# A change to a kernel

A Trainium2 kernel in raw Bass. Each change is traced through the code before it is run; then its result is given, and at the end why.

## The inputs

From the reference program:

~~~python
D_MODEL = 1024
BATCH = 1
SEQ = 512
DEPTH = 1
DEC_BATCH = 8
DEC_SEQ = 4
PAST_LEN = 2048
PAGE_SIZE = 128
ATTN_HEADS = 8
ATTN_KV_HEADS = 2
GROUP = ATTN_HEADS // ATTN_KV_HEADS
HEAD_DIM = 64
ATTN_WIDTH = ATTN_HEADS * HEAD_DIM
KV_WIDTH = ATTN_KV_HEADS * HEAD_DIM
WINDOW = 128
ROPE_THETA = 10000.0
GLA_HEADS = 4
GLA_KEY_WIDTH = D_MODEL // 2
GLA_VALUE_WIDTH = D_MODEL
GLA_DK = GLA_KEY_WIDTH // GLA_HEADS
GLA_DV = GLA_VALUE_WIDTH // GLA_HEADS
GLA_GATE_RANK = 16
GLA_GATE_NORMALIZER = 16.0
GLA_CHUNK = 16
N_GROUPS = 4
EXPERTS_PER_GROUP = 8
N_EXPERTS = N_GROUPS * EXPERTS_PER_GROUP
TOP_K_IN_GROUP = 2
EXPERT_FF = 256
EPS = 1e-6
IN_PROJ_WIDTH = ATTN_WIDTH + 2 * KV_WIDTH + 2 * GLA_KEY_WIDTH + 2 * GLA_VALUE_WIDTH + GLA_GATE_RANK + 2 * D_MODEL
kernel_name = 'hybrid_swa_gla_hmoe_step'
_drawn_inputs = setup_inputs
def setup_inputs(seed: int = 0) -> dict:
    key = jax.random.key(seed)
    ks = jax.random.split(key, 24)
    f32 = jnp.float32
    L = DEPTH
    def nrm(k, shape, scale):
        return jax.random.normal(k, shape, f32) * scale
    return {
        'x_prompt': nrm(ks[0], (BATCH, SEQ, D_MODEL), 1.0),
        'x_sample': nrm(ks[1], (DEC_BATCH, DEC_SEQ, D_MODEL), 1.0),
        'cache_win_k': nrm(ks[2], (L, DEC_BATCH, WINDOW, ATTN_KV_HEADS, HEAD_DIM), 1.0),
        'cache_win_v': nrm(ks[3], (L, DEC_BATCH, WINDOW, ATTN_KV_HEADS, HEAD_DIM), 1.0),
        'state_gla': nrm(ks[4], (L, DEC_BATCH, GLA_HEADS, GLA_DK, GLA_DV), 0.5),
        'norm_mix': 1.0 + nrm(ks[5], (L, D_MODEL), 0.02),
        'w_in': nrm(ks[6], (L, D_MODEL, IN_PROJ_WIDTH), D_MODEL ** -0.5),
        'w_gla_f2': nrm(ks[7], (L, GLA_GATE_RANK, GLA_KEY_WIDTH), GLA_GATE_RANK ** -0.5),
        'b_gla_f': nrm(ks[8], (L, GLA_KEY_WIDTH), 0.1),
        'gla_norm': 1.0 + nrm(ks[9], (L, GLA_DV), 0.02),
        'attn_sinks': nrm(ks[10], (L, ATTN_HEADS), 0.5),
        'w_proj_attn': nrm(ks[11], (L, ATTN_WIDTH, D_MODEL), ATTN_WIDTH ** -0.5),
        'w_proj_gla': nrm(ks[12], (L, GLA_VALUE_WIDTH, D_MODEL), GLA_VALUE_WIDTH ** -0.5),
        'w_out': nrm(ks[13], (L, D_MODEL, D_MODEL), D_MODEL ** -0.5),
        'norm_ffn': 1.0 + nrm(ks[14], (L, D_MODEL), 0.02),
        'w_router_group': nrm(ks[15], (L, D_MODEL, N_GROUPS), D_MODEL ** -0.5),
        'b_router_group': nrm(ks[16], (L, N_GROUPS), 0.01),
        'w_router_expert': nrm(ks[17], (L, D_MODEL, N_EXPERTS), D_MODEL ** -0.5),
        'b_router_expert': nrm(ks[18], (L, N_EXPERTS), 0.01),
        'w_exp_gate': nrm(ks[19], (L, N_EXPERTS, D_MODEL, EXPERT_FF), D_MODEL ** -0.5),
        'w_exp_up': nrm(ks[20], (L, N_EXPERTS, D_MODEL, EXPERT_FF), D_MODEL ** -0.5),
        'w_exp_down': nrm(ks[21], (L, N_EXPERTS, EXPERT_FF, D_MODEL), EXPERT_FF ** -0.5),
        'norm_final': 1.0 + nrm(ks[22], (D_MODEL,), 0.02),
    }
def setup_inputs(seed=0):
    import zlib
    import numpy as np
    out = dict(_drawn_inputs(seed))
    spreads = {}
    factors = {'gla_norm': 3.848,
     'attn_sinks': 8.0,
     'b_router_group': 14.817,
     'b_router_expert': 3.118,
     'norm_final': 7.961}
    for name, (base, spread) in spreads.items():
        noise = np.random.default_rng([zlib.crc32(name.encode()), seed]).standard_normal(out[name].shape)
        drawn = base * np.exp(spread * noise) if base else spread * noise
        out[name] = __import__('jax').numpy.asarray(drawn.astype(out[name].dtype))
    for name, factor in factors.items():
        out[name] = (out[name] * factor).astype(out[name].dtype)
    return out
~~~

## The kernel

This version passes the check below. Parts that the changes do not touch are left out, as marked.

~~~python
import concourse.bass as bass
from concourse import mybir
from contextlib import ExitStack
import numpy as np
D, NTOK, NPROMPT, NB = 1024, 544, 512, 5
KC = D // 128
AH, KVH, HD, M4 = 8, 2, 64, 4
GH, DK, DV = 4, 128, 256
DB, DS, WIN = 8, 4, 128
NE, NG, EPG, FF = 32, 4, 8, 256
EPS = 1e-6
HALF = NTOK // 2
# ... lines 13 to 24 left out
def shape_constants():
# ... lines 26 to 53 left out
    parts["steps"] = np.broadcast_to(CAP * np.arange(1, 9), (128, 8))
# ... lines 55 to 65 left out
    for n, a in ((n, parts[n]) for n in order):
        where[n] = (at, a.shape[1])
        at += a.shape[1]
        cols.append(a.astype(f))
# ... lines 70 to 78 left out
def decoder_step(nc, a, o):
# ... lines 80 to 99 left out
    LA = at("gla_log_decay", [128, GH, NTOK], F, D0 + 34816)
# ... lines 101 to 114 left out
    QT = at("attn_qT", [128, M4, NTOK], F, D0 + 58880)
# ... lines 116 to 122 left out
    ZT = at("decay_tmp", [128, GH, NTOK], F, D0 + 77056)
    SS = at("s_scores", [128, 2, 160], F, D0 + 85760)
# ... lines 125 to 149 left out
    WGU = [at(f"expert_gate_up_{b}", [128, 2, 2, KC, FF], F, off) for b, off in enumerate((D0, D0 + 49152, H0))]
    WDN = [at(f"expert_down_{b}", [128, 2, 2, D], F, off) for b, off in enumerate((D0 + 32768, W1))]
# ... lines 152 to 186 left out
    V4 = at("s_gla_v", [128, 2, 128], F, E0 + 1536)
# ... lines 188 to 237 left out
    ICS = [late(f"scatter_column_{u}", [128, 1], I) for u in range(2)]
    assert late_used[0] <= W0, late_used[0] - W0
    assert used[0] <= 229344, used[0]
    ident = cst("ident")
    h2_d = nc.dram_tensor("h2_scratch", [NTOK, D], F, kind="Internal").ap()
    tok_d = nc.dram_tensor("token_out_scratch", [2 * NTOK, D], F, kind="Internal").ap()
    win = a["w_in"][0]
    xp, xs = a["x_prompt"][0], a["x_sample"].rearrange("b t d -> (b t) d")
    def rows(bl):
        return 128 if bl < 4 else 32
    def xrows(bl):
        return xp[bl * 128:(bl + 1) * 128, :] if bl < 4 else xs
    def slot(u):
        return (u + 1) % 2
    def raw(u):
        return RAW[:, slot(u), :]
    KIND = {}
    for h in range(2):
        KIND[h] = ("q", 0, h)
        for g in range(2):
            KIND[7 + 2 * g + h] = ("v", g, h)
            KIND[18 + 2 * g + h] = ("r", g, h)
            KIND[31 + 2 * g + h] = ("out", g, h)
    KIND[2] = ("kv", 0)
    for j in range(4):
        KIND[3 + j] = ("qkg", j)
    for j in range(KC):
        KIND[11 + j if j < 7 else 22] = ("gate", j)
        KIND[23 + j] = ("proj", j)
    V_UNIT = 7
    R_UNIT = 18
    OUT_UNIT = 31
    NU = 35
    def by_rows(u):
        return KIND[u][0] in ("q", "kv", "v", "r", "out")
    def halves(u):
        return KIND[u][0] in ("q", "v", "r", "out")
    def gives_result(u):
        return not (halves(u) and KIND[u][2] == 0)
    def order(u):
        return ORDER if by_rows(u) else range({"qkg": 2, "gate": 4, "proj": 1}[KIND[u][0]])
    def unit_loads(u):
        kind, j = KIND[u][0], KIND[u][1]
        if halves(u):
            src = a["w_out"][0] if kind == "out" else win
            c0 = 512 * j + {"q": COLS["q"], "v": COLS["vg"], "r": COLS["rg"], "out": 0}[kind]
            half = KIND[u][2]
            return [(raw(u).rearrange("p (k n) -> p k n", n=512),
                     src[half * 512:(half + 1) * 512, c0:c0 + 512].rearrange("(k p) n -> p k n", p=128))]
        if kind == "kv":
            return [(raw(u).rearrange("p (k n) -> p k n", n=256), win[:, 512:768].rearrange("(k p) n -> p k n", p=128))]
        if kind == "qkg":
            c = COLS["qg"] + 256 * j
            return [(raw(u).rearrange("p (k n) -> p k n", n=256), win[:, c:c + 256].rearrange("(k p) n -> p k n", p=128))]
        if kind == "gate":
            dst = raw(u).rearrange("p (k g n) -> p k g n", k=KC, g=2)
            return [(dst[:, :, g, :], win[:, c + 128 * j:c + 128 * j + 128].rearrange("(k p) n -> p k n", p=128))
                    for g, c in ((0, COLS["ga"]), (1, COLS["gb"]))]
        dst = raw(u)[:, 0:1536].rearrange("p (k n) -> p k n", n=128)
        pa, pg = a["w_proj_attn"][0], a["w_proj_gla"][0]
        out = [(dst[64 * g:64 * g + 64, 0:4, :],
                pa[256 * g:256 * g + 256, 128 * j:128 * j + 128].rearrange("(m d) n -> d m n", d=64)) for g in range(2)]
        return out + [(dst[:, 4:12, :], pg[:, 128 * j:128 * j + 128].rearrange("(k p) n -> p k n", p=128))]
    def unit_size(u):
        return 1536 if KIND[u][0] == "proj" else 2048
    unit_full = []
    total = [0, 0]
    for u in range(NU):
        total[slot(u)] += 16 * len(unit_loads(u))
        unit_full.append(total[slot(u)])
    side = {}
    def slots(us):
        return [(u, i) for u in us for i in range(len(order(u)))]
    side[(2, 1)] = [("T", 4), ("CT", 0)]
    side[(2, 2)] = [("T", 0)]
    side[(2, 3)] = [("T", 1), ("CT", 1)]
    side[(2, 4)] = [("T", 2), ("F", 0), ("T", 3)]
    bslots, cslots, dslots = slots(range(3, V_UNIT)), slots(range(V_UNIT, 11)), slots(range(11, R_UNIT))
    side[bslots[0]] = [("SQ", 0), ("Z", 0)]
    side[bslots[1]] = [("SN", 0), ("ST", 0), ("Z", 1)]
    side[bslots[2]] = [("SV", 0), ("Z", 2), ("SW", 0)]
# ... lines 319 to 329 stand in the diff
    for n in range(4):
        for st in range(5):
            side[dslots[5 * n + st]] = [("G", n, st)]
    side[dslots[14]].append(("SP", 0))
    side[dslots[20]] = [("SA", 0), ("OR", 0)]
# ... lines 335 to 342 stand in the diff
            side[(after, i + 1) if i < NB - 1 else (after + 1, 0)] = [("GT", g, bl)]
    side[(NU - 1, 2)] = [("XT", 0)]
    side[(NU - 1, 3)] = [("XT", 1), ("LG", 0), ("XT", 2), ("LG", 1)]
    side[(NU - 1, 4)] = [("XT", 4), ("LG", 2), ("XT", 3), ("LG", 4), ("LG", 3)]
    def side_steps(u, i):
        return side.get((u, i), [])
    kw = dict
    with ExitStack() as ctx:
        BANKS = ctx.enter_context(nc.psum_tensor("bank", [128, 8, 512], F))
        P = [BANKS[:, i, :] for i in range(8)]
        def sem(name):
            return ctx.enter_context(nc.semaphore(name))
        ident_in, tables_in, params_in, norm_in = (sem(n) for n in ("ident_in", "tables_in", "params_in", "norm_in"))
        x_in = [sem(f"x_in{i}") for i in range(NB)]
        rope_in, cache_in = sem("rope_in"), sem("cache_in")
        raw_in = [sem("raw_in0"), sem("raw_in1")]
        hi_done, lo_done = sem("hi_done"), sem("lo_done")
        memset_done = sem("memset_done")
        squares, variance, root, h_rows = sem("squares"), sem("variance"), sem("root"), sem("h_rows")
        h_turned, h_hi, h_lo = sem("h_turned"), sem("h_hi"), sem("h_lo")
        main_mm = sem("main_mm")
        q_roped, k_roped, v_copied = sem("q_roped"), sem("k_roped"), sem("v_copied")
        f_mm, low_out, z_mm, z_out, z_abs, decay_ready = (
            sem(n) for n in ("f_mm", "low_out", "z_mm", "z_out", "z_abs", "decay_ready"))
        qg_out, vg_out, r_silu = (sem(n) for n in ("qg_out", "vg_out", "r_silu"))
        qk_turned, qk_out, ck_turned, ck_out = (sem(n) for n in ("qk_turned", "qk_out", "ck_turned", "ck_out"))
        dve_step = sem("dve_step")
        sq_mm, s_exp, s_norm, s_exp_in = (sem(n) for n in ("sq_mm", "s_exp", "s_norm", "s_exp_in"))
        sp_turned, sp_out, sv_mm, at_hi, at_lo = (sem(n) for n in ("sp_turned", "sp_out", "sv_mm", "at_hi", "at_lo"))
        sc_out = sem("sc_out")
        qs_mm, qs_max, qs_exp, qs_norm, qs_turned, pt_out, qv_mm = (
            sem(n) for n in ("qs_mm", "qs_max", "qs_exp", "qs_norm", "qs_turned", "pt_out", "qv_mm"))
        kv_stored, win_stored = sem("kv_stored"), sem("win_stored")
        (k_arg, k_exp, kq_ready, b_arg, b_exp, b_ready) = (sem(n) for n in ("k_arg", "k_exp", "kq_ready", "b_arg", "b_exp", "b_ready"))
        (ga_mm, ga_out, gk_turned, gk_out, gat_turned, gat_out, gd_mm, go_out, gu_out) = (
            sem(n) for n in ("ga_mm", "ga_out", "gk_turned", "gk_out", "gat_turned", "gat_out", "gd_mm", "go_out", "gu_out"))
        pstate_stored = sem("pstate_stored")
        s_arg, s_exps, s_ready = sem("s_arg"), sem("s_exps"), sem("s_ready")
        sa_mm, sa_out, sk_turned, sk_out = (sem(n) for n in ("sa_mm", "sa_out", "sk_turned", "sk_out"))
        so_mm, so_out, skm_ready, su_mm, su_out = (sem(n) for n in ("so_mm", "so_out", "skm_ready", "su_mm", "su_out"))
        state_in = [sem("state_in0"), sem("state_in1")]
        state_stored = [sem("state_stored0"), sem("state_stored1")]
        o_squares = sem("o_squares")
        g_rows, g_turned, gt_hi, gt_lo = (sem(n) for n in ("g_rows", "g_turned", "gt_hi", "gt_lo"))
        h4_out, y4_out, y4_in, s_masked, ss_mm = (sem(n) for n in ("h4_out", "y4_out", "y4_in", "s_masked", "ss_mm"))
        sg_out, m_read, m_sum, mt_hi, mt_lo = (sem(n) for n in ("sg_out", "m_read", "m_sum", "mt_hi", "mt_lo"))
        x2_in, x2_out = sem("x2_in"), sem("x2_out")
        router_scaled, xt_turned, x2t_a, x2t_v = (sem(n) for n in ("router_scaled", "xt_turned", "x2t_a", "x2t_v"))
        h2_stored, lg_mm, lg_out, half_sums = (sem(n) for n in ("h2_stored", "lg_mm", "lg_out", "half_sums"))
        l_exp_in, l_exp, sel_ready, rank_mm, rank_read = (
            sem(n) for n in ("l_exp_in", "l_exp", "sel_ready", "rank_mm", "rank_read"))
        digits_ready, rows_hot, table_mm, rows_ready = (
            sem(n) for n in ("digits_ready", "rows_hot", "table_mm", "rows_ready"))
        over_hot, over_mm, over_ready, iters_ready = (sem(n) for n in ("over_hot", "over_mm", "over_ready", "iters_ready"))
        gate_up_in = [sem(f"gate_up_in{b}") for b in range(3)]
        down_in = [sem("down_in0"), sem("down_in1")]
        gathered = [sem("gathered0"), sem("gathered1")]
        scattered = [sem("scattered0"), sem("scattered1")]
        xg_turned, xt_out_a, xt_out_v = (sem(n) for n in ("xg_turned", "xt_out_a", "xt_out_v"))
        gu_done, silu_done, act_done, act_turned, actt_out, dn_done, y_out_a, y_out_v = (
            sem(n) for n in ("gu_done", "silu_done", "act_done", "act_turned", "actt_out", "dn_done", "y_out_a", "y_out_v"))
        columns = sem("columns")
        pool_passed = sem("pool_passed")
        out_rows, x3_ready = sem("out_rows"), sem("x3_ready")
        out_stored = sem("out_stored")
        STEP, count = {}, 0
        for u in range(NU):
            for s in order(u):
                count += 1
                STEP[(u, s)] = count
        def unit_done(u):
            return STEP[(u, order(u)[-1])]
        def s_values(x, g):
            return (AT[64 * g:64 * g + 64, x, :, NPROMPT:NTOK].rearrange("p m (b t) -> p b m t", t=DS),
                    P[6][64 * g:64 * g + 64, 256:512].rearrange("p (b g m t) -> p g b m t", b=DB, g=2, m=M4)[:, g])
        def h_bank(bl, q):
            return P[5 + (2 * POS[bl] + q) % 3]
        def turned_half(dst, t, g, bl, e):
            r = rows(bl)
            out = dst[:, 4 * g:4 * g + 4, 128 * bl:128 * bl + r].rearrange("p (a e) t -> p e a t", e=2)
# ... lines 423 to 429 left out
        def _(sp):
# ... lines 431 to 457 left out
            def load_gate_up(b, experts):
                for half, e in enumerate(experts):
                    for m, name in enumerate(("w_exp_gate", "w_exp_up")):
                        sp.dma_start(WGU[b][:, half, m, :, :].rearrange("p k n -> p (k n)"),
                                     expert_rows(name, e).rearrange("(p k) n -> p (k n)", k=KC)).then_inc(gate_up_in[b], 16)
            def load_down(b, experts):
                for half, e in enumerate(experts):
# ... lines 465 to 508 left out
        def _(pool):
# ... lines 510 to 557 left out
            for i, bl in enumerate(NORM_ORDER):
# ... lines 559 to 615 left out
        def _(pe):
            mm = nc.tensor.matmul
            HTv = HT[:]
            def three(out, stat, mov, ks, first, last):
                for n, k in enumerate(ks):
                    for m, (x, y) in enumerate(((0, 0), (1, 0), (0, 1))):
# ... lines 622 to 630 left out
            def sample_step(stat, chunks, ks0, ks, first, last):
                for n, k in enumerate(ks):
                    for c, chunk in enumerate(chunks):
# ... lines 634 to 751 left out
            def side_pe(step):
# ... lines 753 to 800 left out
                elif kind == "ST":
                    pe.wait_ge(s_norm, 1)
                    for bh in range(2):
                        nc.tensor.transpose(P[5][:, 128 * bh:128 * bh + 128], SS[:, bh, 0:128], ident)
                        ins = nc.tensor.transpose(P[6][0:32, 128 * bh:128 * bh + 128], SS[:, bh, 128:160], ident)
# ... lines 806 to 821 left out
                elif kind == "QS":
# ... lines 823 to 830 left out
                    for m in range(2):
                        for g in range(2):
                            ins = mm(P[5 + g][:, 256 * m + 256 - kn:256 * m + 256],
                                     QT[64 * g:64 * g + 64, 2 * mh + m, 128 * bl:128 * bl + 128], KT[64 * g:64 * g + 64, k0:k0 + kn],
                                     start=True, stop=True)
                    ins.then_inc(qs_mm, 1)
                elif kind == "QT":
# ... lines 838 to 844 left out
                elif kind == "QV":
# ... lines 846 to 916 left out
                elif kind == "SO":
# ... lines 918 to 920 left out
                    for c in range(4):
                        mm(P[(7, 4)[n]][32 * c:32 * c + 32, 0:128], AMT4[32 * c:32 * c + 32, n, :], V4[32 * c:32 * c + 32, n, :],
# ... lines 923 to 929 left out
                elif kind == "SU":
# ... lines 931 to 935 left out
                    for b in range(4):
                        for c in range(4):
                            ins = mm(P[4 + c][:, 128 * b:128 * b + 128], SKM[32 * c:32 * c + 32, (2 * g + q) % 3, b, :], V4[32 * c:32 * c + 32, g, :],
                                     start=True, stop=True, tile_position=(32 * c, 0))
                    ins.then_inc(su_mm, 1)
                elif kind == "SS":
# ... lines 942 to 985 left out
            def run_units(us):
                for u in us:
                    for i, s in enumerate(order(u)):
# ... lines 989 to 1077 left out
        def _(act):
# ... lines 1079 to 1114 left out
            def main(u, s):
# ... lines 1116 to 1130 left out
                elif kind == "v":
                    if s == 4:
                        act.wait_ge(decay_ready, 1)
                        A(V4[:, j, :], P[4][:, 0:128], ACT.Copy).then_inc(vg_out, 1)
# ... lines 1135 to 1168 left out
            def side_act(step):
                kind, n = step[0], step[1]
                if kind == "T":
                    r = rows(n)
                    act.wait_ge(qk_turned, POS[n] + 1)
                    A(QT[:, :, 128 * n:128 * n + r], P[5][:, 0:M4 * r].rearrange("p (m t) -> p m t", m=4), ACT.Copy,
                      scale=float(HD) ** -0.5).then_inc(qk_out, 1)
                    A(KT[:, 128 * n:128 * n + r], P[6][:, 0:r], ACT.Copy).then_inc(qk_out, 1)
                    if n == 4:
                        act.wait_ge(qk_out, 2)
                        for g in range(2):
                            gr = slice(64 * g, 64 * g + 64)
                            ins = A(SQT[gr, :, g, :].rearrange("p b (m t) -> p b m t", m=4),
                                    QT[gr, :, NPROMPT:NTOK].rearrange("p m (b t) -> p b m t", t=DS), ACT.Copy)
# ... lines 1183 to 1191 left out
                elif kind == "ZA":
                    act.wait_ge(z_out, GH)
                    A(ZT[:], LA[:], ACT.Abs).then_inc(z_abs, 1)
                    act.wait_ge(z_abs, 1)
                    A(ZT[:], ZT[:], ACT.Exp, scale=-1.0).then_inc(z_abs, 1)
                elif kind == "ZL":
                    act.wait_ge(z_abs, 2)
                    A(ZT[:], ZT[:], ACT.Ln, bias=1.0).then_inc(z_abs, 1)
                elif kind == "SQ":
                    act.wait_ge(s_exp_in, 1)
                    for bh in range(2):
                        A(SS[:, bh, :], SS[:, bh, :], ACT.Exp, bias=SNM[:, bh:bh + 1], accum_out=SSM[:, bh:bh + 1])
# ... lines 1204 to 1217 left out
                elif kind == "QE":
# ... lines 1219 to 1224 left out
                elif kind == "QT":
# ... lines 1226 to 1231 left out
                elif kind == "QV":
# ... lines 1233 to 1259 left out
                elif kind == "SP":
                    act.wait_ge(s_arg, 1)
                    A(SQB[:], LA[:, :, NPROMPT:NTOK], ACT.Exp, scale=1.0 / 16)
                    A(SKT[:], LA[:, :, NPROMPT:NTOK], ACT.Exp, scale=-1.0 / 16)
                    A(SEBL[:], LA[:, :, NPROMPT + DS - 1:NTOK:DS], ACT.Exp, scale=1.0 / 16)
# ... lines 1265 to 1276 left out
                elif kind == "SS":
# ... lines 1278 to 1302 left out
            def exp_b(c):
# ... lines 1304 to 1307 left out
                A(QB[:], LA[:, :, 128 * c:128 * c + 128], ACT.Exp, scale=1.0 / 16)
                A(EBL[:], LA[:, :, 128 * c + 127], ACT.Exp, scale=1.0 / 16)
                A(KH[:], KH[:], ACT.Exp, scale=1.0 / 16).then_inc(b_exp, 1)
            def run_units(us):
                for u in us:
                    side_first = V_UNIT <= u < R_UNIT
                    for i, s in enumerate(order(u)):
                        steps = side_steps(u, i)
                        ahead = steps if side_first else [step for step in steps if step[0] == "QE"]
# ... lines 1317 to 1319 left out
                        for step in steps:
# ... lines 1321 to 1363 left out
        def _(dve):
            V = nc.vector
            chain = [0]
            def link(ins):
                chain[0] += 1
                ins.then_inc(dve_step, 1)
                dve.wait_ge(dve_step, chain[0])
# ... lines 1371 to 1376 left out
            def split_lo(u):
                dve.wait_ge(hi_done, u + 1)
                n = unit_size(u)
                V.tensor_tensor(WS[:, slot(u), 1, 0:n], RAW[:, slot(u), 0:n], WS[:, slot(u), 0, 0:n].bitcast(F), ALU.subtract).then_inc(lo_done, 1)
# ... lines 1381 to 1386 left out
            def ht_lo(bl):
                n = rows(bl)
                for q in range(2):
                    dve.wait_ge(h_hi, 2 * POS[bl] + q + 1)
                    part = HT[:, :, 4 * q:4 * q + 4, 128 * bl:128 * bl + n]
                    V.tensor_tensor(part[:, 1], h_bank(bl, q)[:].rearrange("p (k n) -> p k n", k=4)[:, :, 0:n],
                                    part[:, 0].bitcast(F), ALU.subtract).then_inc(h_lo, 1)
# ... lines 1394 to 1420 left out
            def main(u, s):
                if not gives_result(u):
                    return
                kind, j = KIND[u][0], KIND[u][1]
                n = rows(s)
                if kind in ("q", "kv"):
                    dve.wait_ge(main_mm, STEP[(u, s)])
                if kind == "q":
                    if s == 4:
                        dve.wait_ge(rope_in, 16)
                        rotate(4, 2, P[4][:, 0:128], QK[:, 4, 0:128].rearrange("p (h d) -> p h d", d=64)).then_inc(q_roped, 1)
                    else:
                        rotate(s, AH, P[s][:], QK[:, s, 0:512].rearrange("p (m g d) -> p g m d", m=4, g=2)).then_inc(q_roped, 1)
                    dve.wait_ge(q_roped, POS[s] + 1)
                elif kind == "kv":
                    rotate(s, KVH, P[s][0:n, 0:128], QK[0:n, s, 512:640].rearrange("p (h d) -> p h d", d=64)).then_inc(k_roped, 1)
                    dve.wait_ge(k_roped, POS[s] + 1)
                elif kind == "r":
                    dve.wait_ge(r_silu, NB * j + POS[s] + 1)
                    if s == 4:
                        dve.wait_ge(so_out, 2)
                        V.scalar_tensor_tensor(out=O4[:, j, :], in0=O4[:, j, :], scalar=ORS[:, 4, j:j + 1], in1=P[4][:, 0:128],
                                               op0=ALU.mult, op1=ALU.mult).then_inc(g_rows, 1)
                    else:
                        for e in range(2):
                            h = 2 * j + e
                            o_h = VG[:, s, 256 * h:256 * h + 256]
                            ins = V.scalar_tensor_tensor(out=o_h, in0=o_h, scalar=ORS[:, s, h:h + 1], in1=P[s][:, 256 * e:256 * e + 256],
                                                         op0=ALU.mult, op1=ALU.mult)
                        ins.then_inc(g_rows, 1)
                elif kind == "proj":
                    dve.wait_ge(main_mm, STEP[(u, s)])
                    dve.wait_ge(sg_out, 4 * KC)
                    if j:
                        dve.wait_ge(mt_hi, j)
                        dve.wait_ge(mt_lo, 2 * j)
                    b0 = 4 if j % 2 == 0 else 0
                    for br in range(2):
                        for hf in range(2):
                            ins = V.scalar_tensor_tensor(out=MTMP[:, br, HALF * hf:HALF * hf + HALF],
                                                         in0=SG[:, j, br, HALF * hf:HALF * hf + HALF], scalar=1.0,
                                                         in1=P[b0 + 2 * br + hf][:, 0:HALF], op0=ALU.add, op1=ALU.mult)
                        ins.then_inc(m_read, 1)
                    dve.wait_ge(m_read, 2 * j + 2)
                    V.tensor_tensor(MTMP[:, 0, :], MTMP[:, 0, :], MTMP[:, 1, :], ALU.add).then_inc(m_sum, 1)
                    dve.wait_ge(m_sum, j + 1)
                    dve.wait_ge(mt_hi, j + 1)
                    V.scalar_tensor_tensor(out=MT[1][:, j, :], in0=MTMP[:, 0, :], scalar=0.5, in1=MT[0][:, j, :].bitcast(F),
                                           op0=ALU.mult, op1=ALU.subtract).then_inc(mt_lo, 2)
                elif kind == "out":
                    if s == 4:
                        if j == 0:
                            dve.wait_ge(x2_in, 16 * NB)
                        else:
                            dve.wait_ge(squares, 2 * NB)
                            V.tensor_scalar(SSB[:], SSH[:, 0, :], 1.0 / D, EPS, ALU.mult, ALU.add).then_inc(half_sums, 1)
                        return
                    dve.wait_ge(main_mm, STEP[(u, s)])
                    x = X2[:, s, 512 * j:512 * j + 512]
                    V.tensor_tensor(x, x, P[s][:], ALU.add).then_inc(x2_out, 1)
                    if s == 2:
                        dve.wait_ge(y4_in, 64 * (j + 1))
                        x = X2[0:32, 4, 512 * j:512 * j + 512]
                        V.tensor_tensor(x, x, Y4R[:, 512 * j:512 * j + 512], ALU.add).then_inc(x2_out, 1)
                    if j and s == 0:
                        link(V.memset(LG[:, 4, :], 0.0))
                    if j and s in (1, 2):
                        inverse_root(s - 1)
                        normed_rows(s - 1)
            def inverse_root(bl):
                n = rows(bl)
                dve.wait_ge(root, NB + 2 + NORM_ORDER.index(bl) + 1)
                link(V.reciprocal(RST[0:n, bl:bl + 1], RST[0:n, bl:bl + 1]))
            def normed_rows(bl):
                n = rows(bl)
                dve.wait_ge(norm_in, 32)
                V.scalar_tensor_tensor(out=H2[0:n, bl, :], in0=X2[0:n, bl, :], scalar=RST[0:n, bl:bl + 1],
                                       in1=NFFN[0:n, :], op0=ALU.mult, op1=ALU.mult).then_inc(h_rows, 1)
            def side_dve(step):
                kind, n = step[0], step[1]
                if kind == "Z":
                    dve.wait_ge(z_mm, n + 1)
                    for hf in range(2):
                        ins = V.tensor_scalar(LA[:, n, HALF * hf:HALF * hf + HALF], P[(7, 4)[hf]][:, 0:HALF],
                                              BG[:, n:n + 1], None, ALU.add)
                    ins.then_inc(z_out, 1)
                elif kind == "ZS":
                    if n == 0:
                        dve.wait_ge(z_abs, 3)
                        link(V.scalar_tensor_tensor(out=ZT[:], in0=LA[:], scalar=0.0, in1=ZT[:], op0=ALU.min, op1=ALU.subtract))
                    for h in (2 * n, 2 * n + 1):
                        ins = V.tensor_tensor_scan(out=LA[:, h, :], data0=cst("scan"), data1=ZT[:, h, :], initial=0.0,
                                                   op0=ALU.mult, op1=ALU.add)
                    if n:
                        ins.then_inc(decay_ready, 1)
                elif kind == "SQ":
                    dve.wait_ge(tables_in, 16)
                    dve.wait_ge(sq_mm, 1)
                    ps = P[5][:, 0:320].rearrange("p (b k) -> p b k", b=2)
                    V.tensor_tensor(SS[:, :, 0:128], ps[:, :, 0:128], cst("s_old").unsqueeze(1).to_broadcast([128, 2, 128]), ALU.add)
                    link(V.tensor_tensor(SS[:, :, 128:160], ps[:, :, 128:160], cst("s_new").rearrange("p (b k) -> p b k", b=2), ALU.add))
                    link(V.tensor_reduce(SMX[:], SS[:], axis=AX.X, op=ALU.max))
                    sk = SINKS[:].to_broadcast([128, 2])
                    link(V.tensor_tensor(SMX[:], SMX[:], sk, ALU.max))
                    V.tensor_tensor(SSK[:], sk, SMX[:], ALU.subtract)
                    V.tensor_scalar(SNM[:], SMX[:], -1.0, None, ALU.mult).then_inc(s_exp_in, 1)
                elif kind == "SN":
                    dve.wait_ge(s_exp, 1)
                    link(V.tensor_tensor(SSM[:], SSM[:], SSK[:], ALU.add))
                    link(V.reciprocal(SSM[:], SSM[:]))
                    V.tensor_tensor(SS[:], SS[:], SSM[:].unsqueeze(2).to_broadcast([128, 2, 160]), ALU.mult).then_inc(s_norm, 1)
                elif kind == "SW":
                    dve.wait_ge(at_hi, 1)
                    for g in range(2):
                        lo, src = s_values(1, g)
                        ins = V.tensor_tensor(lo, src, s_values(0, g)[0].bitcast(F), ALU.subtract)
                    ins.then_inc(at_lo, 1)
                elif kind == "QS":
                    w, mh = n % 2, n % 2
                    k0 = 0 if n >= 2 else 128
                    dve.wait_ge(qs_mm, n + 1)
                    if n == 0:
                        dve.wait_ge(kv_stored, 16 * (2 + 2 * DB))
                    if n >= 2:
                        dve.wait_ge(qs_turned, n - 1)
                    for q in range(2):
                        ins = V.tensor_tensor(SC[:, w, 2 * q:2 * q + 2, k0:256],
                                              P[5 + q][:].rearrange("p (m k) -> p m k", m=2)[:, :, k0:256],
                                              cst("window")[:, k0:256].unsqueeze(1).to_broadcast([128, 2, 256 - k0]), ALU.add)
                    ins.then_inc(sc_out, 1)
                    dve.wait_ge(sc_out, n + 1)
                    link(V.tensor_reduce(MX[:, w, :], SC[:, w, :, k0:256], axis=AX.X, op=ALU.max))
                    sk = SINK[:].rearrange("p (g m) -> p g m", g=2)[:, :, 2 * mh:2 * mh + 2]
                    mx, esk = (t[:, w, :].rearrange("p (g m) -> p g m", g=2) for t in (MX, ESK))
                    link(V.tensor_tensor(mx, mx, sk, ALU.max))
                    V.tensor_tensor(esk, sk, mx, ALU.subtract)
                    V.tensor_scalar(NMX[:, w, :], MX[:, w, :], -1.0, None, ALU.mult).then_inc(qs_max, 1)
                elif kind == "QN":
                    w = n % 2
                    k0 = 0 if n >= 2 else 128
                    dve.wait_ge(qs_exp, n + 1)
                    link(V.tensor_tensor(DEN[:, w, :], SUM[:, w, :], ESK[:, w, :], ALU.add))
                    link(V.reciprocal(DEN[:, w, :], DEN[:, w, :]))
                    V.tensor_tensor(SC[:, w, :, k0:256], SC[:, w, :, k0:256],
                                    DEN[:, w, :].unsqueeze(2).to_broadcast([128, 4, 256 - k0]), ALU.mult).then_inc(qs_norm, 1)
                elif kind == "QV":
                    bl, mh = n // 2, n % 2
                    dve.wait_ge(at_hi, n + 2)
                    V.tensor_tensor(AT[:, 1, 2 * mh:2 * mh + 2, 128 * bl:128 * bl + 128],
                                    P[7][:, 0:256].rearrange("p (m t) -> p m t", m=2),
                                    AT[:, 0, 2 * mh:2 * mh + 2, 128 * bl:128 * bl + 128].bitcast(F), ALU.subtract).then_inc(at_lo, 1)
                elif kind == "GP":
                    dve.wait_ge(qg_out, 16)
                    dve.wait_ge(decay_ready, 1)
                    dve.wait_ge(qv_mm, 8)
                    link(V.memset(AM[:], 0.0))
                    decays_arg(0)
                    to_end_arg(0)
                    decays_use(0)
                    to_end_use(0)
                elif kind == "G":
                    st = step[2]
                    if st == 0:
                        dve.wait_ge(ga_mm, n + 1)
                        if n:
                            dve.wait_ge(gat_turned, n)
                        for i in range(4):
                            w = 32 * (i + 1)
                            pr = slice(32 * i, 32 * i + 32)
                            ins = V.tensor_tensor(AM[pr, :, 0:w], P[5][pr, :].rearrange("p (h s) -> p h s", h=GH)[:, :, 0:w],
                                                  cst("causal")[pr, 0:w].unsqueeze(1).to_broadcast([32, GH, w]), ALU.mult)
                        ins.then_inc(ga_out, 1)
                    elif st == 1:
# ... lines 1594 to 1612 left out
                elif kind == "SP":
                    b4 = LA[:, :, NPROMPT:NTOK].rearrange("p h (b t) -> p h b t", t=DS)
                    V.tensor_tensor(SKH[:].rearrange("p h (b t) -> p h b t", t=DS), b4[:, :, :, DS - 1:DS].to_broadcast([128, GH, DB, DS]),
                                    b4, ALU.subtract).then_inc(s_arg, 1)
# ... lines 1617 to 1660 left out
                elif kind == "SU":
# ... lines 1662 to 1672 left out
                elif kind == "SS":
                    dve.wait_ge(ss_mm, 1)
                    o_rstd(slice(4, 5), slice(0, 2), P[7][:, 0:2].unsqueeze(1), NB + 2)
                elif kind == "GT":
# ... lines 1677 to 1679 left out
                    for e in range(2):
                        out, turned = turned_half(GT[:, 1], t, g, bl, e)
                        upper = turned_half(GT[:, 0], t, g, bl, e)[0]
                        ins = V.scalar_tensor_tensor(out=out, in0=turned, scalar=GNC[:, e:e + 1], in1=upper.bitcast(F),
                                                     op0=ALU.mult, op1=ALU.subtract)
# ... lines 1685 to 1698 left out
            def k_ref(c, i):
                return LA[:, :, 128 * c + 32 * i + 15]
            def decays_arg(c):
                if c:
                    dve.wait_ge(ga_mm, c)
                b = LA[:, :, 128 * c:128 * c + 128]
                for i in range(4):
                    w = 32 * (i + 1)
                    kd = KD[:, KOFF[i] * GH:(KOFF[i] + w) * GH].rearrange("p (h w) -> p h w", h=GH)
                    V.tensor_tensor(kd, k_ref(c, i).unsqueeze(2).to_broadcast([128, GH, w]), b[:, :, 0:w], ALU.subtract)
                bq = b.rearrange("p h (i t) -> p h i t", i=4)
                V.tensor_tensor(QD[:].rearrange("p h (i t) -> p h i t", i=4), bq,
                                bq[:, :, :, 15:16].to_broadcast([128, GH, 4, 32]), ALU.subtract).then_inc(k_arg, 1)
# ... lines 1712 to 1718 left out
            def to_end_arg(c):
                if c:
                    dve.wait_ge(gk_turned, c)
                b = LA[:, :, 128 * c:128 * c + 128]
                V.tensor_tensor(KH[:], b[:, :, 127:128].to_broadcast([128, GH, 128]), b, ALU.subtract).then_inc(b_arg, 1)
# ... lines 1724 to 1727 left out
            def run_units(us):
                for u in us:
                    for i, s in enumerate(order(u)):
# ... lines 1731 to 1755 left out
            V.tensor_tensor(RG[2][:], lg, per_token(R1["gmax"], NG), ALU.subtract).then_inc(l_exp_in, 1)
# ... lines 1757 to 1762 left out
            V.tensor_tensor(R1["d"][:], R1["v2"][:], R1["v1"][:], ALU.subtract).then_inc(l_exp_in, 1)
# ... lines 1764 to 1785 left out
            V.tensor_tensor(RANK[:], ranks, per_expert(cst("half_row")), ALU.subtract).then_inc(rank_read, 1)
# ... lines 1787 to 1805 left out
            def over_tiles():
                cmp = CMP[:].rearrange("p (e s) -> p e s", s=8)
                link(V.tensor_tensor(cmp, RE1["count"][:].unsqueeze(2).to_broadcast([128, NE, 8]),
                                     cst("steps").unsqueeze(1).to_broadcast([128, NE, 8]), ALU.is_gt))
# ... lines 1810 to 1812 left out
                link(V.tensor_tensor(RE1["start"][:], RE1["cum"][:], RE1["tiles"][:], ALU.subtract))
# ... lines 1814 to 1816 left out
            def over_places():
                cmp2 = CMP[:, 0:2 * NB * 8].rearrange("p (j s) -> p j s", s=8)
                link(V.tensor_tensor(cmp2, R2["rank"][:].unsqueeze(2).to_broadcast([128, 2 * NB, 8]),
                                     cst("steps").unsqueeze(1).to_broadcast([128, 2 * NB, 8]), ALU.is_ge))
# ... lines 1821 to 1925 left out
~~~

## The check

Each version is built for the chip and then run in the instruction-level simulator with its race detector on. The run must end, and the outputs must be finite and agree with the reference within bounds. A version can fail by a data race, a semaphore race, a deadlock, NaN or inf, wrong values, a read of memory that it has not written, or a refusal by the build. The simulator fills memory that was never written with NaN and refuses most reads of bytes that still belong to an earlier tile.

## Change 1, to the kernel above

~~~diff
--- before.py
+++ after.py
@@ -319,11 +319,13 @@
     side[bslots[3]] = [("QS", 0), ("Z", 3)]
     side[bslots[4]] = [("QE", 0), ("QN", 0), ("QS", 1), ("ZA", 0)]
     side[bslots[5]] = [("QE", 1), ("QN", 1), ("QT", 0), ("ZL", 0)]
-    side[bslots[6]] = [("QV", 0), ("QS", 2), ("ZS", 0)]
-    side[bslots[7]] = [("QE", 2), ("QN", 2), ("QT", 1), ("ZS", 1)]
-    for i, steps in enumerate(("V1 S3", "E3 N3 T2", "V2 S4", "E4 N4 T3", "V3 S5", "E5 N5 T4", "V4 S6", "E6 N6 T5", "V5 S7", "E7 N7 T6",
+    side[bslots[6]] = [("QV", 0), ("QS", 2)]
+    side[bslots[7]] = [("QE", 2), ("QN", 2), ("QT", 1)]
+    for i, steps in enumerate(("V1 S3", "T2 E3 N3", "V2 S4", "T3 E4 N4", "V3 S5", "T4 E5 N5", "V4 S6", "T5 E6 N6", "V5 S7", "T6 E7 N7",
                                "V6", "T7", "V7")):
         side[cslots[i]] = [("Q" + step[0], int(step[1])) for step in steps.split()]
+    side[cslots[10]].append(("ZS", 0))
+    side[cslots[12]].append(("ZS", 1))
     side[cslots[14]] = [("GP", 0)]
     HI_SLOT = {V_UNIT + 1: 1}
     LO_SLOT = {5: 0, 6: 0, V_UNIT: 0, V_UNIT + 1: 1, V_UNIT + 2: 0, V_UNIT + 3: 0}
@@ -335,8 +337,8 @@
     for g in range(2):
         side[dslots[21 + g]] = [("SO", g)]
         for q in range(2):
-            side[dslots[23 + 2 * g + q]] = [("SU", g, q)]
-    side[dslots[27]] = [("SS", 0)]
+            side[dslots[(23, 25, 26, 27)[2 * g + q]]] = [("SU", g, q)]
+    side[(R_UNIT, 0)] = [("SS", 0)]
     for g in range(2):
         after = R_UNIT + 2 * g + 1
         for i, bl in enumerate(ORDER):
~~~

### Trace

1. The diff, in order.
- Hunk 1a: `("ZS", 0)` leaves `bslots[6]` and `("ZS", 1)` leaves `bslots[7]`. They touch ZT, LA, z_abs and decay_ready.
- Hunk 1b: in the `cslots` list the odd entries become `T.. E.. N..` instead of `E.. N.. T..`. This touches SC, banks 5 and 6, qs_exp, qs_norm and qs_turned.
- Hunk 1c: ZS 0 is appended to `cslots[10]` and ZS 1 to `cslots[12]`.
- Hunk 2a: SU goes from dslots 23, 24, 25, 26 to 23, 25, 26, 27 (banks 4 to 7, SKM).
- Hunk 2b: SS goes from `dslots[27]` to `(R_UNIT, 0)` (P[7], ORS).

2. Slot numbers. `bslots = slots(range(3, V_UNIT))` covers units 3 to 6 of kind qkg, two steps each: 8 slots. `cslots` covers units 7 to 10. KIND gives 7 = ("v",0,0), 8 = ("v",0,1), 9 = ("v",1,0), 10 = ("v",1,1). Each goes by rows with five steps, so there are 20 slots. Unit 7 is slots 0–4, unit 8 is 5–9 and unit 9 is 10–14. So `cslots[10]` is unit 9, i=0, and `cslots[12]` is unit 9, i=2. ZS moves from before unit 7 into unit 9.

3. Who needs ZS? The DVE code has `if n: ins.then_inc(decay_ready, 1)`, so only ZS 1 raises decay_ready, once. Two printed waits use it. GP at `cslots[14]` has `dve.wait_ge(decay_ready, 1)`, which comes after slot 12 on the same queue, so it is met. The other is in ACT's `main`, kind "v": `if s == 4: act.wait_ge(decay_ready, 1)`, then `A(V4[:, j, :], P[4][:, 0:128], ACT.Copy)`.

4. Which slot holds that ACT wait? `gives_result` excludes half 0, so the first v unit with a result is unit 8 (j=0). The definition of ORDER is left out. `side[(2, 1)] = [("T", 4), ...]` and then T 0, T 1, T 2 suggest that it starts with 4, which would give `cslots[5]`. Wherever 4 stands in ORDER, the wait lies in slots 5 to 9.

5. Question: can DVE reach slot 12 while ACT stands at that wait? In ACT's `run_units`, `side_first = V_UNIT <= u < R_UNIT` is true for unit 8, so `ahead = steps`: the slot's own side steps come before main, and later slots' steps come after it. The Trainium skill's PSUM page calls the ScalarE and VectorE queues strict FIFO, so nothing behind a blocked wait gets past it.

6. Run with 4 first. ACT at slot 5 does QT 4, QE 5, then main (8,4), and blocks at decay_ready 0. DVE does QN 5 at slot 5 and reaches slot 6, "V4 S6". QV 4 there has `dve.wait_ge(at_hi, 6)`. ACT's QV body is left out, but the AT high half comes from P[7], which GpSimd cannot read, and the raising side is not in the printed DVE QV. Independently, slot 7 holds E6 N6: DVE's QN 6 has `dve.wait_ge(qs_exp, 7)`, and QE 6 is an ACT side step of slot 7, behind the blocked main. DVE therefore cannot reach slot 12.

7. Run with 4 last, as the most lenient case. ACT blocks at slot 9 after its QT 6 and QE 7. DVE reaches slot 10, "V6" then ZS 0: QV 6 has `dve.wait_ge(at_hi, 8)`. Its ACT step stands in slot 10, after main (8,4). ZS 1 at slot 12 stays out of reach here too, so the cycle does not hang on ORDER: ACT waits for decay_ready from DVE, and DVE waits for ACT's later attention steps.

8. Could the old placement have avoided this? ZS 1 was at `bslots[7]`, in unit 6, ahead of every v unit. There DVE's `z_abs` wait of 3 is fed by ZA and ZL at bslots 4 and 5. The move is thus what opens the cycle.

9. The reordered list: T2 before E3 N3 at slot 1 needs qs_norm of n=2, given by QN 2 at `bslots[7]`. T7 at slot 11 follows N7 at slot 9. DVE's QS n waits `qs_turned` n-1; QS 3 needs 2, from T0 and T1, both earlier. This order holds.

10. SU and SS: dslots has 28 entries, so 27 exists. SU keeps its sequence. SS at (18, 0) still precedes DVE's r use of ORS in unit 19. The PE waits for banks 4 and 7 there are left out, so bank order cannot be judged; it would be met later anyway.

11. Weighing: the ACT–DVE cycle is met in unit 8 on every schedule, before anything in the dslots. The one unseen part is how ACT calls main at lines 1317–1319. The forecast is a deadlock.

Verdict before the run: it deadlocks (chance of passing: 4 in 100).

### Result

The version deadlocked.

~~~text
DeadlockException: Deadlock detected!
simulate(): machine quiescent with 43 timeline(s) still parked — deadlock:
  core 0 I-2080: parked on SemWait { wait: SyncWait { sync_type: semaphore, id: 150, ant_name: Some("sc_out"), wait_mode: sem_ge_imm, wait_value: Some(7), wait_reg: None }, receive_overhead_ns: 29 }
  core 0 I-2097: parked on DeviceAcq
~~~

## Trying a fix

Step 6 found it. The count `sc_out` 7 comes from QS 6 in `cslots[6]`, behind QV 4, so ACT likely blocks in slot 5. The parked queues are unnamed, and 41 timelines are unprinted. ZS 1 must precede unit 8, while V4 keeps its wait.

~~~diff
--- before.py
+++ after.py
@@ -325,6 +325,6 @@
                                "V6", "T7", "V7")):
         side[cslots[i]] = [("Q" + step[0], int(step[1])) for step in steps.split()]
-    side[cslots[10]].append(("ZS", 0))
-    side[cslots[12]].append(("ZS", 1))
+    side[cslots[1]].append(("ZS", 0))
+    side[cslots[3]].append(("ZS", 1))
     side[cslots[14]] = [("GP", 0)]
     HI_SLOT = {V_UNIT + 1: 1}
~~~

Slots 1 and 3 lie in unit 7, whose half 0 gives no result, so ACT supplies QE 3 and QE 4 before its first wait on `decay_ready`. ZS still leaves the qkg units, and the reordered attention list stays. The remaining risk is in the second hunk: SS now follows into unit 18, and left-out bank waits may have relied on its old place between SU and the r matmuls. A pass is more likely than not. Chance of passing: 69 in 100.

The patched version passed the check.

The pass confirms that `decay_ready` is raised in time with ZS in unit 7; the simulator ran it, not a chip. The patch cures the fault and gives up the placement in unit 9. The cause's "must precede unit 8" is too strict: by the printed lines, `cslots[5]`, after QN 5, should do too, though that was not run and rests on the left-out lines by which ACT and DVE walk a slot. ACT's slot 5 and the bank waits in the forecast were guesses. Both hunks passed together; neither was tested alone.

## Why change 1 failed

The rule that decides the case is strict FIFO on the ScalarE and VectorE queues, from the Trainium skill's PSUM page, together with `side_first`, which fixes what stands behind ACT's wait. Before the change, program order on DVE protected these lines: `decay_ready` was raised before any step that needs ACT's work from unit 8.

A chip would hang too (not run): the hang page of the Trainium skill lists unsatisfiable semaphore waits as a cause.

The trace in hindsight. The forecast was right. Steps 3 to 6 decided it and hold. Step 11 overstates in calling lines 1317–1319 the one unseen part: ACT's `QV` and `QE` bodies are left out too.

Recounted: 8 bslots, 20 cslots, 28 dslots, `at_hi` 6 for n = 4 and 8 for n = 6, `qs_exp` 7 for n = 6; all agree.

The place of 4 in `ORDER`, a guess in step 4, is likely first: the unmet `sc_out` wait fits that, since step 7's case would have let `QS` 6 run. Left-out lines carried step 6 (ACT's `QV` raising `at_hi`), the `QT` wait in step 9, and step 10. The patched version keeps the reordered T, E, N list and the `SU` and `SS` moves, so those doubts close in the simulator.

To carry over. When a step that raises a semaphore is moved later in a hand-made slot schedule, find every wait on it on other engines, and check that nothing the moved step's queue needs first stands behind one of those waits.
